# A change to a kernel

A Trainium2 kernel in raw Bass. Each change is traced through the code before it is run; then its result is given, and at the end why.

## The inputs

From the reference program:

~~~python
D_MODEL = 1024
BATCH = 1
SEQ = 512
DEPTH = 1
CHUNK = 64
Q_BLOCK = 128
NORM_EPS = 1e-6
MLA_HEADS = 8
MLA_Q_RANK = 384
MLA_KV_RANK = 256
MLA_NOPE = 64
MLA_ROPE = 32
MLA_QK_DIM = MLA_NOPE + MLA_ROPE
MLA_V = 64
ROPE_THETA = 10000.0
FOX_HEADS = 8
FOX_HEAD_DIM = 64
FOX_WIDTH = FOX_HEADS * FOX_HEAD_DIM
SSM_HEADS = 16
SSM_HEAD_DIM = 64
SSM_INNER = SSM_HEADS * SSM_HEAD_DIM
SSM_GROUPS = 2
SSM_STATE = 128
SSM_CONV = 4
SSM_XBC = SSM_INNER + 2 * SSM_GROUPS * SSM_STATE
D_FF = 2816
FFN_CONV = 3
N_BRANCH = 3
MLA_OUT = MLA_HEADS * MLA_V
MLA_IN = MLA_Q_RANK + MLA_KV_RANK + MLA_ROPE
FOX_IN = 3 * FOX_WIDTH + FOX_HEADS
SSM_IN = SSM_INNER + SSM_XBC + SSM_HEADS
GATE_IN = N_BRANCH * D_MODEL
D_IN = MLA_IN + FOX_IN + SSM_IN + GATE_IN
PLE_DIM = 256
BRANCH_WIDTH = D_MODEL // 2
N_BRANCH_2 = 4
SG_BLOCK = 128
SG_GROUPS = 4
SG_WIDTH = BRANCH_WIDTH
GLA_HEADS = 4
GLA_DK = 64
GLA_DV = BRANCH_WIDTH // GLA_HEADS
GLA_RANK = 16
GLA_TAU = 16.0
ATT_HEADS = 8
ATT_BAND = 9
def setup_inputs(seed=0):
    out = dict(first_inputs(seed))
    for name, value in second_inputs(seed + 1).items():
        if name != "x":
            out[name + "_2"] = value
    return out
def setup_inputs(seed=0):
    import zlib
    import numpy as np
    out = dict(_drawn_inputs(seed))
    spreads = {}
    factors = {'norm_mix_g': 3.041,
     'b_gate': 8.0,
     'mla_q_norm_g': 8.0,
     'mla_kv_norm_g': 8.0,
     'mla_q_gain': 8.0,
     'mla_k_gain': 8.0,
     'fox_q_gain': 8.0,
     'fox_k_gain': 8.0,
     'ssm_conv_b': 22.78,
     'ssm_D': 180.979,
     'ssm_norm_g': 20.242,
     'norm_ffn_g': 3.566,
     'ffn_conv_b': 7.219,
     'sg_ln_g_2': 42.073,
     'sg_ln_b_2': 172.765,
     'gla_b_a_2': 5.881,
     'gla_norm_g_2': 37.459,
     'conv_dw_b_2': 19.132,
     'conv_ln_g_2': 145.233,
     'conv_ln_b_2': 200.0,
     'b_gate_2': 29.6,
     'norm3_g_2': 200.0,
     'b_ple_gate_2': 200.0,
     'norm1_g_2': 2.783,
     'sg_b_2': 29.363,
     'gla_w_a2_2': 3.502,
     'att_rel_bias_2': 24.466,
     'norm2_g_2': 8.0,
     'p_2': 8.0,
     'w_ple_gate_2': 8.0,
     'w_ple_2': 8.0}
    for name, (base, spread) in spreads.items():
        noise = np.random.default_rng([zlib.crc32(name.encode()), seed]).standard_normal(out[name].shape)
        drawn = base * np.exp(spread * noise) if base else spread * noise
        out[name] = __import__('jax').numpy.asarray(drawn.astype(out[name].dtype))
    for name, factor in factors.items():
        out[name] = (out[name] * factor).astype(out[name].dtype)
    return out
~~~

## The kernel

This version passes the check below. Parts that the changes do not touch are left out, as marked.

~~~python
from contextlib import ExitStack
import numpy as np
import concourse.bass as bass
from concourse import mybir
F32 = mybir.dt.float32
F32R = mybir.dt.float32r
I32 = mybir.dt.int32
ALU = mybir.AluOpType
ACT = mybir.ActivationFunctionType
AX = mybir.AxisListType.X
P = 128
EPS = 1e-6
# ... lines 13 to 16 left out
def build(nc, A, out):
    S, DM = A["x"].shape[1:]
    NT = S // P
# ... lines 20 to 22 left out
    DQ = NOPE + ROPE
    HEADS = 8
    HD = 64
# ... lines 26 to 31 left out
    RING = 3
    SLAB = 256 * KT
    NB = 8
    STEPS = 4 * NT
# ... lines 36 to 43 left out
    first, second = ([(n, *x) for x in branch_order(4)] for n in range(2))
# ... lines 45 to 51 left out
    with ExitStack() as ctx:
        def sb(name, shape, dt=F32):
            return ctx.enter_context(nc.sbuf_tensor(name, shape, dt))
        def sem(name):
            return ctx.enter_context(nc.semaphore(name))
# ... lines 57 to 70 left out
        WH = sb("WH", [P, RING, SLAB], F32R)
        with ExitStack() as again:
            WL = again.enter_context(nc.sbuf_tensor("WL", [P, RING, SLAB], F32R))
        W = sb("W", [P, RING, SLAB])
# ... lines 75 to 131 left out
        def at(off, *shape, area=None):
            n = int(np.prod(shape))
            v = (arena if area is None else area)[:, off:off + n]
            if len(shape) == 1:
                return v
            names = "abcd"[:len(shape)]
            return v.rearrange(f"p ({' '.join(names)}) -> p {' '.join(names)}",
                               **{c: s for c, s in zip(names, shape)})
        def bc(ap, shape):
            return ap.to_broadcast(shape)
        pe_done = sem("pe_done")
        bank_free = [sem(f"bank_free{b}") for b in range(NB)]
        slab_in = [sem(f"slab_in{b}") for b in range(RING)]
        slab_hi = sem("slab_hi")
# ... lines 146 to 151 stand in the diff
        scalar_end = sem("scalar_end")
        vector_end = sem("vector_end")
        gpsimd_end = sem("gpsimd_end")
        consts = sem("consts")
# ... lines 156 to 255 left out
        def step_of(tags, step):
            j = step % STEPS
            return tags[step // STEPS], j, j // NT, j % NT
        def by_tile(*places):
            return [v[:, 0:2 * (t + 1) * P] for t, v in enumerate(places)]
        def heads_p():
            q = beside(2112, 1536)
            return by_tile(q[:, 0:256], q[:, 256:768], q[:, 768:1536], at(4608, 1024))
        def heads_pt():
            a, b = at(11840, 768), at(23552, 1792)
            return by_tile(a[:, 0:256], a[:, 256:768], b[:, 0:768], b[:, 768:1792])
        def band_p():
            q = at(18432, 2560)
            return by_tile(q[:, 0:256], q[:, 256:768], q[:, 768:1536], q[:, 1536:2560])
        def band_pt():
            q = at(0, 2560)
            return by_tile(q[:, 0:256], q[:, 256:768], q[:, 768:1536], q[:, 1536:2560])
# ... lines 273 to 304 left out
        slabs = []
# ... lines 306 to 313 left out
        TAPS_SLAB, LAST_TAPS = 10, 10
# ... lines 315 to 317 left out
        slab_of = {}
        def use(eng, name):
            eng.wait_ge(pe_done, DONE[name])
            return ps[HOME[name][0]]
        def freed(ins, name):
            ins.then_inc(bank_free[HOME[name][0]], 1)
        def taken(eng, name):
            eng.wait_ge(bank_free[HOME[name][0]], HOME[name][1] + 1)
# ... lines 326 to 337 left out
        def _(pe):
            parts = [0]
            def bank(name, counted=True, pinned=None, hold=False):
                if pinned is None:
                    pinned = ring.pop(0)
                    if not hold:
                        ring.append(pinned)
                HOME[name] = (pinned, uses[pinned])
                if counted:
                    DONE[name] = len(DONE) + 1
                slab_of[name] = len(slabs) - 1
                if uses[pinned]:
                    pe.wait_ge(bank_free[pinned], uses[pinned])
                uses[pinned] += 1
                return ps[pinned]
# ... lines 353 to 366 left out
            def gemm_f(name, w, kt, c0, tiles, src, n0=0, between=None):
                for c in range(tiles):
                    b = bank((name, n0 + c))
                    for k in range(kt):
                        sl = slice(c0 + c * P, c0 + (c + 1) * P)
                        mm = product(b[:, :], [x[:, k, sl] for x in w], src(k), k == 0, k == kt - 1)
                    mm.then_inc(pe_done, 1)
                    if between is not None and c == tiles // 2 - 1:
                        between()
            def gemm_t(name, w, kt, c0, n, src, half=0):
                for t in range(NT):
# ... lines 378 to 380 left out
                    mm.then_inc(pe_done, 1)
            def gemm_t_long(name, full, c0, src, half=0, k0=0, kn=None, between=None):
                kn = KT if kn is None else kn
                banks = []
                starts = list(range(kn % 4 - 4 if kn % 4 else 0, kn, 4))
                for ks in starts:
                    kt = ks + 4 - max(ks, 0)
                    ks = max(ks, 0)
                    w = slab(kt, 512, full[:, k0 + ks:k0 + ks + kt, c0:c0 + 512])
                    last_slab = ks + kt == kn
                    for t in range(NT):
                        if ks == 0:
                            banks.append(bank((name, t, half), counted=False, hold=between is not None))
                        for k in range(kt):
                            mm = product(banks[t][:, :], src(ks + k, t), [x[:, k, :] for x in w],
                                         ks + k == 0, last_slab and k == kt - 1)
                        if last_slab:
                            mm.then_inc(pe_done, 1)
                            DONE[name, t, half] = len(DONE) + 1
                        elif t == NT - 1:
                            mm.then_inc(slab_part, 1)
                            parts[0] += 1
                            release[-1] = (slab_part, parts[0])
                        if between is not None and ks == 0:
                            between(t)
                    if ks == 0:
                        ring.extend(b for b in range(NB) if b not in ring)
                for t in range(NT):
                    slab_of[name, t, half] = len(slabs) - 1
                slab_read()
# ... lines 411 to 424 left out
            def hnt(k, t):
# ... lines 426 to 432 left out
            def gemm_f_by_halves(name, w, tiles, between=None, arrived=None):
                banks = [bank((name, c), counted=False) for c in range(tiles)]
                for half in range(2):
                    if half == 1:
                        if between is not None:
                            between()
                        norm_half(1)
                    cols = slice(half * S // 2, (half + 1) * S // 2)
                    for k in range(KT):
                        if half == 0 and arrived is not None:
                            arrived(k)
                        normed(k, half)
                        for c in range(tiles):
                            mm = product(banks[c][:, cols], [x[:, k, c * P:(c + 1) * P] for x in w],
                                         [HH[:, k, cols], HL[:, k, cols]], k == 0, k == KT - 1)
                            if half == 1 and k == KT - 1:
                                mm.then_inc(pe_done, 1)
                                DONE[name, c] = len(DONE) + 1
            def pair(off, tiles):
# ... lines 452 to 457 left out
            def norm_half(half):
                tag, n, _ = norm_now
                pe.wait_ge(xn_ready, NT * n + 2 * half + 2)
                for i, ks in enumerate(NORM_BANKS):
                    b = bank((tag, half, i))
                    for j, k in enumerate(ks):
                        for t in range(2):
# ... lines 465 to 471 stand in the diff
                    tag, j, pair, t = step_of(tags, step)
                    for r in (2 * j, 2 * j + 1):
                        if turned(r) == r:
                            b, c = bank((tag, "PT", r)), 0
                        pe.wait_ge(odd_weights_ready if r % 2 else weights_ready, first + step + 1)
                        for kb in range(t + 1):
                            tr = pe.transpose(b[:, (c + kb) * P:(c + kb + 1) * P],
                                              weights(p, r)[:, kb * P:(kb + 1) * P], ident[:, :])
# ... lines 480 to 496 stand in the diff
                    taken(pe, (tag, "PT", turned(2 * j + 1)))
                    if t >= 2:
                        taken(pe, (tag, "PT", 2 * j))
                    for kb in range(t + 1):
                        for odd in range(2):
                            h = 2 * pair + odd
                            mm = pe.matmul(o[HD * odd:HD * odd + HD, t * P:(t + 1) * P],
                                           v(tag)[:, kb, h * HD:(h + 1) * HD],
                                           turned_weights(pts, 2 * j + odd)[:, kb * P:(kb + 1) * P],
                                           start=(kb == 0), stop=(kb == t))
# ... lines 507 to 513 stand in the diff
                        outputs(step - LAG - 2)
                        outputs(step - LAG - 1)
                    if beside_scores is not None:
                        beside_scores(step)
# ... lines 518 to 529 left out
            def turn_head(tag, which, h, src, d):
                b = bank((tag, which, h))
                for t in range(NT):
                    tr = pe.transpose(b[0:d, t * P:(t + 1) * P], src[:, t, h, 0:d], ident[:, :])
                tr.then_inc(pe_done, 1)
# ... lines 535 to 537 left out
            after_heads = [None]
            def pe_init():
# ... lines 540 to 543 left out
                pe.transpose(bank("gain")[:, 0:KT], rows[0:KT, 0, :], ident[0:KT, 0:KT]).then_inc(pe_done, 1)
            def pe_mla():
                def first_parameters():
                    pe.wait_ge(first_params_in, 16 * (len(first_params) - 1))
                    pe.transpose(bank(("par", 0))[:, 0:P], rows[:, 0, :], ident[:, :]).then_inc(pe_done, 1)
                def parameters():
                    pe.wait_ge(params_in, 16 * (len(place) - len(first_params)))
                    for j in range(1, NPAR):
                        b = bank(("par", j))
                        pe.transpose(b[:, 0:P], rows[:, j, :], ident[:, :]).then_inc(pe_done, 1)
# ... lines 554 to 566 left out
                for half in range(2):
# ... lines 568 to 570 left out
                    if half == 0:
# ... lines 572 to 576 left out
                        tr.then_inc(pe_done, 1)
# ... lines 578 to 584 left out
                        mm.then_inc(pe_done, 1)
# ... lines 586 to 589 left out
                full = A["w_in"][0].rearrange("(k p) n -> p k n", p=P)
                gemm_t_long("fq", full, 672, hnt)
                pe.wait_ge(heads_ready, 1)
                turn_heads("mla", "QT", at(7168, NT, HEADS, DQ), DQ)
                gemm_t_long("fk", full, 1184, hnt)
                pe.wait_ge(heads_ready, 2)
                turn_heads("mla", "KT", at(10240, NT, HEADS, DQ), DQ)
                pe.wait_ge(f_ready, 1)
                b = bank("FT")
# ... lines 599 to 602 left out
                tr.then_inc(pe_done, 1)
                gemm_t_long("fv", full, 1696, hnt)
                QT, KT_ = at(15360, HEADS, S), at(19456, HEADS, S)
                Qf, Kf = beside(0, NT, HEADS, 66), at(7168, NT, HEADS, 66)
                V = {"mla": at(13312, NT, 512), "fox": at(9280, NT, 512)}
                rows_of = {"mla": DQ, "fox": 66}
                def ready(tag, pair):
                    last = HEADS - 1 if tag == "mla" else 2 * pair + 1
                    taken(pe, (tag, "QT", last))
                    taken(pe, (tag, "KT", last))
                def turn_fox(step):
                    h, keys = divmod(step - NT, 2)
                    if 0 <= h < HEADS:
                        pe.wait_ge(heads_ready, 4)
                        if keys:
# ... lines 618 to 627 stand in the diff
                def turn_conv(c):
                    pe.wait_ge(act_ready, c + 1)
                    b = bank(("xtok", c))
                    src = acc[:, c % 3, :] if c < 8 else at(16384, 4, S)[:, c - 8, :]
                    for t in range(NT):
                        tr = pe.transpose(b[:, t * P:(t + 1) * P], src[:, t * P:(t + 1) * P], ident[:, :])
                    tr.then_inc(pe_done, 1)
                SS, EB = at(19456, S), at(25088, NT, P)
                gemm_t_long("z", full, 2216, hnt, 0, between=after_heads[0])
                gemm_t_long("z", full, 2728, hnt, 1)
                b = bank("ss")
# ... lines 639 to 641 left out
                tr.then_inc(pe_done, 1)
                b = bank("cdec")
# ... lines 644 to 646 left out
                mm.then_inc(pe_done, 1)
# ... lines 648 to 661 left out
                def yturn(t):
                    for half in range(2):
# ... lines 664 to 669 left out
                        tr.then_inc(pe_done, 1)
                for t in range(NT):
# ... lines 672 to 676 left out
                    mm.then_inc(pe_done, 1)
                    def arow(q):
                        b = bank(("ai", t, q))
                        pe.wait_ge(diagonals_ready, 4 * t + q + 1)
                        pe.matmul(b[:, :], split_at(25088, NT, P)[:, t, :], split_at(19456, S),
                                  start=True, stop=True).then_inc(pe_done, 1)
                    if t > 0:
                        taken(pe, ("up", t - 1, 1))
                        for g in range(2):
                            b = bank(("yo", t, g))
                            pe.matmul(b[:, :], BC[:, 2 + g, tok], St[:, g * 512:(g + 1) * 512],
                                      start=True, stop=True).then_inc(pe_done, 1)
                    if t < NT - 1:
                        for g in range(2):
# ... lines 691 to 693 left out
                            pe.matmul(b[:, :], Bt[:, t, g * P:(g + 1) * P], xw[:, g * 512:(g + 1) * 512],
                                      start=True, stop=True).then_inc(pe_done, 1)
# ... lines 696 to 699 left out
                    for q in range(4):
# ... lines 701 to 707 left out
                        if q % 2 == 1:
                            mm.then_inc(pe_done, 1)
# ... lines 710 to 756 left out
            def pe_wout(tag, name, need, off):
                mg = pair(off, KT)
                full = A[name][0].rearrange("(k p) n -> p k n", p=P)
# ... lines 760 to 765 left out
                for half in range(2):
                    gemm_t_long(tag, full, 512 * half, src, half)
            def pe_down(tag, name, k0, kn, need):
                full = A[name][0].rearrange("(k p) n -> p k n", p=P)
                ht = pair(0, kn)
# ... lines 771 to 776 left out
                for half in range(2):
                    gemm_t_long(tag, full, 512 * half, src, half, k0, kn)
# ... lines 779 to 787 left out
            def pe_band():
                for i, name in enumerate(("aq", "ak")):
                    for j in range(2):
                        c = 2576 + 512 * i + 256 * j
                        w = slab(KT, 256, win(c, c + 256, "w_in_2"))
# ... lines 793 to 806 stand in the diff
                gemm_f("gasm", w, KT, 0, 1, hn)
                slab_read()
                wa2, alr = at(25344, 256), at(22528, S)
                def decays(t):
                    if t == 0:
                        pe.wait_ge(decay_in, 16)
                        taken(pe, ("gasm", 0))
                        for c in range(2):
                            b = bank(("la", c))
                            pe.matmul(b[:, :], wa2[0:16, c * P:(c + 1) * P], alr[0:16, :],
                                      start=True, stop=True).then_inc(pe_done, 1)
                gemm_t_long("gv", full, 1536, hnt, between=decays)
# ... lines 819 to 827 left out
                for c in range(2):
                    b = bank(("kd", c))
                    for t in range(NT):
                        tr = pe.transpose(b[:, t * P:(t + 1) * P], kd[:, c, t * P:(t + 1) * P], ident[:, :])
                    tr.then_inc(pe_done, 1)
                column_sums("cvar", at(11776, S), 2)
                kz, v = at(16384, NT, 2, 256), at(14336, NT, 512)
                def updates(c0):
                    taken(pe, ("kd", 1))
                    taken(pe, ("gv", NT - 1, 0))
                    for c in range(c0, c0 + 4, 2):
                        two = [bank(("upd", c)), bank(("upd", c + 1))]
                        for pair in range(2):
                            for j in range(2):
# ... lines 842 to 845 left out
                                if pair == 1:
                                    mm.then_inc(pe_done, 1)
# ... lines 848 to 867 left out
                def outputs(t):
# ... lines 869 to 876 left out
                    mm.then_inc(pe_done, 1)
# ... lines 878 to 886 left out
                for t in range(NT):
                    pe.wait_ge(gla_out_ready, t + 1)
                    for k in range(4):
                        tr = pe.transpose(banks[k][:, t * P:(t + 1) * P], o[:, t, k * P:(k + 1) * P], ident[:, :])
                        if t == NT - 1:
                            tr.then_inc(pe_done, 1)
            def pe_sgu():
# ... lines 894 to 899 left out
                tr.then_inc(pe_done, 1)
# ... lines 901 to 907 left out
                for g in range(4):
# ... lines 909 to 912 left out
                    mm.then_inc(pe_done, 1)
# ... lines 914 to 922 left out
            def column_sums(name, src, nth):
                b = bank(name)
                pe.wait_ge(conv_added, nth)
                pe.matmul(b[:, :], ones[:, :], src, start=True, stop=True).then_inc(pe_done, 1)
# ... lines 927 to 934 left out
            def pe_ple():
                pt, pin = pair(0, 2), at(24576, NT, 256)
                full = A["w_ple_gate_2"][0].rearrange("(k p) n -> p k n", p=P)
                def beside(t):
                    if t == 1:
                        norm_half(1)
                    if t == 3:
                        pe.wait_ge(ple_in, 16)
                        for k in range(2):
# ... lines 944 to 946 left out
                            tr.then_inc(pe_done, 1)
# ... lines 948 to 950 left out
                for half in (1, 0):
                    for t in range(NT):
# ... lines 953 to 956 left out
                        mm.then_inc(pe_done, 1)
                slab_read()
                ws = [slab(4, 512, full[:, 0:4, 512:1024])]
                for t in range(NT):
# ... lines 961 to 965 left out
                    mm.then_inc(pe_done, 1)
                slab_read()
            program = {
                "init": lambda: (pe_init(), norm("n1", 0)), "mla": pe_mla,
# ... lines 970 to 973 left out
                "convin": pe_convin, "band": pe_band, "sgu": pe_sgu, "gla": pe_gla, "gates2": pe_gates2,
# ... lines 975 to 978 left out
            for s in stages:
                program[s]()
                stage_slabs.append(len(slabs) - 1)
                stage_done.append(len(DONE))
        @block.sync
        def _(sp):
            def parameters():
                sp.wait_ge(rows_zero, 1)
                for ap, start, n in place:
                    if start >= P:
                        sp.dma_start(rows[start % P:start % P + n, start // P, 0:ap.shape[1]], ap)\
                            .then_inc(params_in, 16)
                sp.dma_start(posi[:, :], A["positions"].rearrange("a (t p) -> p (a t)", p=P),
                              allow_slow_non_contiguous=True).then_inc(small_in, 16)
                sp.dma_start(qgr[:, :], A["mla_q_gain"][0, NOPE:DQ].partition_broadcast(P)).then_inc(small_in, 16)
                sp.dma_start(kgr[:, :], A["mla_k_gain"][0, NOPE:DQ].partition_broadcast(P)).then_inc(small_in, 16)
                sp.dma_start(drow[:, :], A["ssm_D"][0].partition_broadcast(P)).then_inc(small_in, 16)
                sp.dma_start(hb[32:32 + HEADS, 0:1], A["fox_b_f"].rearrange("l h -> h l"), allow_slow_non_contiguous=True).then_inc(small_in, 16)
                sp.dma_start(hb[96:96 + SH, 1:2], A["ssm_dt_bias"].rearrange("l h -> h l"), allow_slow_non_contiguous=True).then_inc(small_in, 16)
                sp.dma_start(hb[0:SH, 2:3], A["ssm_A_log"].rearrange("l h -> h l"), allow_slow_non_contiguous=True).then_inc(small_in, 16)
            sp.wait_ge(rows_zero, 1)
            ap, start, n = first_params[0]
# ... lines 1001 to 1010 stand in the diff
                if i == RING:
                    parameters()
                if i >= RING:
                    sp.wait_ge(*release[i - RING])
                dst = W[:, i % RING, 0:kt * cols].rearrange("p (k n) -> p k n", k=kt)
                c = 0
                for ap in pieces:
                    n = ap.shape[-1]
                    sp.dma_start(dst[:, :, c:c + n], ap).then_inc(slab_in[i % RING], 16)
                    c += n
            if STOP is None:
                dst = out[0].rearrange("(t p) d -> p t d", p=P)
                for t in range(NT):
                    sp.wait_ge(x_ready, NT + t + 1)
                    sp.dma_start(dst[:, t, :], X[:, t, :]).then_inc(out_done, 16)
                sp.wait_ge(out_done, 16 * NT)
        def boundary(eng, own, k):
            eng.drain().then_inc(own, 1)
            eng.wait_ge(pe_done, stage_done[k])
            for end in (scalar_end, vector_end, gpsimd_end):
                if end is not own:
                    eng.wait_ge(end, k + 1)
        @block.gpsimd
        def _(pool):
# ... lines 1035 to 1042 left out
            def pool_heads():
                causal = at(11328, S)
                use(pool, ("mla", "KT", HEADS - 1))
# ... lines 1046 to 1048 left out
                attention(0, 2 * STEPS, heads_p())
            def pool_init():
# ... lines 1051 to 1059 left out
                link(pool.affine_select(out=tri[:, :], in_=ones[:, :], compare_op=ALU.is_ge, fill=0.0,
                                        base=0, pattern=[[1, P]], channel_multiplier=-1))
                chunk_mask()
                for i in range(ROPE // 2):
# ... lines 1064 to 1069 stand in the diff
                xt, xw = at(12288, NT, DM), at(21504, DM)
                TS = at(19968, NT, P)
                HQ = [P, SH, HD]
                def hv(ap):
# ... lines 1074 to 1102 left out
            def attention(first, steps, p):
                for step in range(steps):
                    pool.wait_ge(sums_inverted, first + step + 1)
                    s = 2 * (step % STEPS) + 1
                    pool.tensor_scalar(weights(p, s), weights(p, s), rowinv[:, s:s + 1], None, ALU.mult)\
                        .then_inc(odd_weights_ready, 1)
# ... lines 1109 to 1133 left out
        def _(act):
            chain = [0]
            roots = [0]
            made = [0]
            def split(upto):
                while made[0] < min(upto + 1, len(slabs)):
                    j = made[0]
                    n = slabs[j][0] * slabs[j][1]
                    act.wait_ge(slab_in[j % RING], 16 * loaded(j))
                    act.activation(WH[:, j % RING, 0:n], W[:, j % RING, 0:n], ACT.Copy).then_inc(slab_hi, 1)
                    made[0] += 1
            def split_piece(j, q):
                assert made[0] == j
                n = slabs[j][0] * slabs[j][1] // 4
                sl = slice(q * n, q * n + n)
                act.wait_ge(slab_in[j % RING], 16 * loaded(j))
                ins = act.activation(WH[:, j % RING, sl], W[:, j % RING, sl], ACT.Copy)
                if q < 3:
                    ins.then_inc(slab_piece, 1)
                else:
                    ins.then_inc(slab_hi, 1)
                    made[0] += 1
            def result(name):
                split(slab_of[name] + 1)
                return use(act, name)
# ... lines 1159 to 1183 left out
            def act_norm(n, gain, tag=None):
                def evict(half, k0=0, k1=KT):
                    cols = slice(half * S // 2, (half + 1) * S // 2)
                    for k in range(k0, k1):
                        i, j = norm_bank(k)
                        b = use(act, (f"n{n + 1}", half, i))
                        act.activation(HH[:, k, cols], b[:, 256 * j:256 * j + 256], ACT.Copy,
                                       scale=pcol(gain, k)).then_inc(hi_ready, 1)
                if tag is None:
                    act.wait_ge(one_in, 1)
                    act.activation(hb[:, 7:8], hb[:, 7:8], ACT.Sqrt)
                    act.wait_ge(consts, 1)
                    act.wait_ge(x_in[0], 16)
                    first_square(0, 1)
# ... lines 1198 to 1208 stand in the diff
                        first_root(t)
                    split(1)
                    evict(1)
                    return
                act_only_splits(tag)
                act.activation(hb[:, 7:8], ones[:, 0:1], ACT.Sqrt)
                for t in range(NT):
                    if t == NT - 1:
                        evict(0)
# ... lines 1218 to 1220 left out
                evict(1)
            def attention(tags, first, p, pts, beside_scores=None):
                steps = len(tags) * STEPS
                for now in range(steps + LAG):
                    if now < steps:
                        tag, j, pair, t = step_of(tags, now)
                        for s in (2 * j, 2 * j + 1):
                            taken(act, (tag, "S", s))
                            act.activation(weights(p, s), weights(p, s), ACT.Exp, bias=rowneg[:, s:s + 1],
                                           scale=-1.0, accum_out=rowsum[:, s:s + 1]).then_inc(probs_ready, 1)
                    step = now - LAG
                    tag, j, pair, t = step_of(tags, step)
                    if step >= 0 and t >= 2:
                        if step >= 4:
                            act.wait_ge(pairs_out, first + step - 3)
                        for r in (2 * j, 2 * j + 1):
                            b = use(act, (tag, "PT", r))
                            freed(act.activation(turned_weights(pts, r), b[:, 0:(t + 1) * P], ACT.Copy), (tag, "PT", r))
                    if beside_scores is not None:
                        beside_scores(now)
# ... lines 1241 to 1246 left out
            def act_mla():
# ... lines 1248 to 1263 left out
                Q, K, V = at(7168, NT, HEADS, DQ), at(10240, NT, HEADS, DQ), at(13312, NT, HEADS, HD)
# ... lines 1265 to 1317 left out
                def beside_scores(step):
# ... lines 1319 to 1332 left out
            def act_ssm():
# ... lines 1334 to 1380 left out
                def scale(t):
                    act.wait_ge(ssm_rs, t + 1)
                    act.activation(xt[:, t, :], xt[:, t, :], ACT.Copy, scale=stat[:, t:t + 1]).then_inc(yn_ready, 1)
# ... lines 1384 to 1404 left out
            def rows_high(tag, n):
# ... lines 1406 to 1412 left out
                for k in range(kt):
                    act.activation(in_tiles(ys[:, k, :]), whole_row(tag, n, k), ACT.Copy).then_inc(hi_ready, 1)
            def gate_out(tag, n, kind, cc, j):
# ... lines 1416 to 1430 left out
                for c in cs:
                    split(slab_of[((tag, "b", n, cc), c)] + 1)
                    if n == count - 1:
                        k = 4 * cc + c
                        act.wait_ge(sum_ready, sums + k + 1)
                        act.activation(mg[:, k, :], MG[:, k, :], ACT.Copy).then_inc(hi_ready, 1)
# ... lines 1437 to 1453 left out
            def act_ffn1(i0, i1):
# ... lines 1455 to 1460 left out
                def high(i):
                    act.wait_ge(prod_ready, i + 1)
                    act.activation(hh[:, i - i0, :], p[:, i % 2, :], ACT.Copy).then_inc(hi_ready, 1)
                for i in range(i0, i1 + 2):
                    if i < i1:
                        for c in range(2):
                            b = result((("up", i), c))
                            if i >= 2:
                                act.wait_ge(acc_ready, n0 + 2 * (i - 2) + c + 1)
                            freed(act.activation(raw[:, i % 2, c, 2:2 + S], b[:, :], ACT.Copy), (("up", i), c))
# ... lines 1471 to 1476 left out
            def act_band():
                QT, KT_, V = at(8192, 4, S), at(10240, 4, S), at(12288, NT, 512)
                for name, dst, sc in (("aq", QT, -HD ** -0.5), ("ak", KT_, 1.0)):
                    for c in range(4):
# ... lines 1481 to 1490 stand in the diff
            def act_gla():
                b = result(("gasm", 0))
                freed(act.activation(at(22528, S)[0:16, :], b[0:16, :], ACT.Copy), ("gasm", 0))
                split(slab_of["gv", 0, 0])
# ... lines 1495 to 1504 left out
                for t in range(NT):
                    b = result(("gv", t, 0))
                    freed(act.activation(v[:, t, :], b[:, :], ACT.Copy), ("gv", t, 0))
# ... lines 1508 to 1517 left out
                for c in range(2):
                    b = result(("gqk", 2 + c))
                    freed(act.activation(kd[:, c, :], b[:, :], ACT.Copy), ("gqk", 2 + c))
# ... lines 1521 to 1600 left out
            def act_ple():
# ... lines 1602 to 1606 left out
                for k in range(2):
                    b = use(act, ("pT", k))
                    act.activation(pt[:, k, :], b[:, :], ACT.Copy).then_inc(hi_ready, 1)
# ... lines 1610 to 1636 left out
            program = {
                "init": lambda: (act_init(), act_norm(0, "mix_g")), "mla": act_mla,
# ... lines 1639 to 1642 left out
                "down1b": lambda: act_norm(2, "norm1", "dn1b"), "convin": act_convin, "band": act_band, "sgu": act_sgu,
# ... lines 1644 to 1655 left out
        def _(dve):
            chain = [0]
            roots = [0]
            made = [0]
            highs = [0]
            def split(upto):
# ... lines 1662 to 1668 stand in the diff
            pieces = [0]
            def split_piece(j, q, high_made=False):
# ... lines 1671 to 1681 stand in the diff
                    ins.then_inc(low_piece, 1)
                if q == 3:
                    ins.then_inc(slab_lo, 1)
                    made[0] += 1
            def result(name):
                split(slab_of[name] + 1)
                return use(dve, name)
# ... lines 1689 to 1754 left out
            def dve_norm(n, gain, tag=None):
# ... lines 1756 to 1770 left out
                def made(t):
# ... lines 1772 to 1780 left out
                    freed(dve.tensor_copy(par[:, 0:KT], b[:, 0:KT]), "gain")
# ... lines 1782 to 1807 left out
            def attention(tags, first, p, pts, mask, dst, beside_scores=None):
                steps = len(tags) * STEPS
                def least(step):
                    tag, j, pair, t = step_of(tags, step)
                    n = (t + 1) * P
                    for s in (2 * j, 2 * j + 1):
                        b = use(dve, (tag, "S", s))
                        if step >= 4:
                            was, i = step_of(tags, step - 4)[:2]
                            use(dve, (was, "PT", turned(2 * i + s % 2)))
                        freed(dve.tensor_tensor_reduce(out=weights(p, s), in0=b[:, 0:n],
                                                       in1=mask(tag, 2 * pair + s % 2)[:, S - n:S],
                                                       scale=1.0, scalar=3.0e38, op0=ALU.add, op1=ALU.min,
                                                       accum_out=rowneg[:, s:s + 1]), (tag, "S", s))
                def divide(step):
                    s = 2 * (step % STEPS)
                    dve.wait_ge(probs_ready, 2 * (first + step + 1))
                    dve.reciprocal(rowinv[:, s:s + 2], rowsum[:, s:s + 2]).then_inc(sums_inverted, 1)
                    dve.wait_ge(sums_inverted, first + step + 1)
                    dve.tensor_scalar(weights(p, s), weights(p, s), rowinv[:, s:s + 1], None, ALU.mult)\
                        .then_inc(weights_ready, 1)
                def copy_turned(step):
                    tag, j, pair, t = step_of(tags, step)
                    if t < 2:
                        b = use(dve, (tag, "PT", 2 * j))
                        if step >= 4:
                            dve.wait_ge(pairs_out, first + step - 3)
                        freed(dve.tensor_copy(pts[t], b[:, 0:2 * (t + 1) * P]), (tag, "PT", 2 * j))
                def output(step):
                    tag, j, pair, t = step_of(tags, step)
                    dve.wait_ge(pairs_out, first + step + 1)
                    b = ps[HOME[tag, "O", pair][0]]
                    src = backwards(b[:, :]) if tag == "band" else in_tiles(b[:, :])
                    freed(dve.tensor_copy(in_tiles(dst[tag][:, pair, :]), src), (tag, "O", pair))
                for now in range(steps + LAG + 2):
                    if now < steps:
                        least(now)
                    if 0 <= now - 1 < steps:
                        divide(now - 1)
                    if 0 <= now - LAG < steps:
                        copy_turned(now - LAG)
                    if now >= 2 * NT and now % NT == 0:
                        output(now - NT - 1)
                    if beside_scores is not None:
                        beside_scores(now)
# ... lines 1853 to 1882 left out
            def dve_mla():
                Q, K = at(7168, NT, HEADS, DQ), at(10240, NT, HEADS, DQ)
# ... lines 1885 to 1951 left out
                def beside_scores(step):
# ... lines 1953 to 1982 left out
            def dve_ssm():
# ... lines 1984 to 2075 left out
                for t in range(NT):
# ... lines 2077 to 2105 left out
                    if t < NT - 1:
                        for g in range(2):
                            sl = slice(g * 512, (g + 1) * 512)
# ... lines 2109 to 2125 left out
                    def diagonal(half):
                        sl = slice(half * 512, (half + 1) * 512)
# ... lines 2128 to 2195 left out
            def add(tag, t, half):
                b = result((tag, t, half))
                sl = slice(half * 512, (half + 1) * 512)
# ... lines 2199 to 2203 left out
            def dve_ffn1(i0, i1):
                raw, acc, p = at(12288, 2, 2, 516), at(14352, 2, 2, S), at(16400, 2, S)
                hh, hl = split_at(0, i1 - i0, S), split_at((i1 - i0) * S, i1 - i0, S)
                for i in range(i0, i1 + 2):
# ... lines 2208 to 2226 left out
                                          acc[:, (i - 1) % 2, 1, :], ALU.mult).then_inc(prod_ready, 1)
                    if i - 2 >= i0:
                        high()
                        dve.tensor_tensor(hl[:, i - 2 - i0, :], p[:, i % 2, :], plain(hh[:, i - 2 - i0, :]),
# ... lines 2231 to 2240 stand in the diff
                        taps(12)
                attention(("band",), 2 * STEPS, band_p(), band_pt(), lambda tag, h: bias[:, h, :],
                          {"band": at(4096, 4, S)}, beside_scores)
            def dve_gla():
                dve.tensor_scalar(stat2[:, 0:2], pcol("gla_b", 0, 2), -1.0, None, ALU.mult).then_inc(gate_bias_ready, 1)
                lv, la, cum, ke = at(20480, 2, S), at(21504, 2, S), at(2048, 2, S), at(3072, 2, S)
                taps(len(TAP_ORDER) - tapped[0] - LAST_TAPS)
# ... lines 2248 to 2251 left out
                for c in range(2):
                    for j in range(8):
                        sl = slice(64 * j, 64 * j + 64)
                        ins = dve.tensor_tensor_scan(cum[:, c, sl], bc(ones[:, 0:1], [P, 64]), la[:, c, sl], 0.0,
# ... lines 2256 to 2258 left out
                taps(LAST_TAPS)
# ... lines 2260 to 2374 left out
            def taps(n):
                glu, y = at(GLU, 4, 542), at(CONV, 4, S)
                for _ in range(n):
                    j, c = TAP_ORDER[tapped[0]]
                    w = pcol("dw_w", 4 * j + c)
                    if j == 0:
                        ins = dve.tensor_scalar(y[:, c, :], glu[:, c, 0:S], w, pcol("dw_b", c), ALU.mult, ALU.add)
                    else:
                        dve.wait_ge(dve_taps, TAP_ORDER.index((j - 1, c)) + 1)
                        ins = dve.scalar_tensor_tensor(y[:, c, :], glu[:, c, j:j + S], w, y[:, c, :],
                                                       ALU.mult, ALU.add)
                    ins.then_inc(dve_taps, 1)
                    tapped[0] += 1
# ... lines 2388 to 2421 left out
            def dve_ple():
# ... lines 2423 to 2434 left out
                def added(t, half):
                    sl = slice(half * 512, half * 512 + 512)
                    dve.tensor_tensor(X[:, t, sl], X[:, t, sl], g[:, half, t, :], ALU.add).then_inc(ple_added, 1)
# ... lines 2438 to 2499 left out
~~~

## The check

Each version is built for the chip and then run in the instruction-level simulator with its race detector on. The run must end, and the outputs must be finite and agree with the reference within bounds. A version can fail by a data race, a semaphore race, a deadlock, NaN or inf, wrong values, a read of memory that it has not written, or a refusal by the build. The simulator fills memory that was never written with NaN and refuses most reads of bytes that still belong to an earlier tile.

## Change 1, to the kernel above

~~~diff
--- before.py
+++ after.py
@@ -146,6 +146,7 @@
         slab_lo = sem("slab_lo")
         slab_piece = sem("slab_piece")
         low_piece = sem("low_piece")
+        first_high = sem("first_high")
         front_square = sem("front_square")
         hi_ready = sem("hi_ready")
         slab_part = sem("slab_part")
@@ -465,7 +466,18 @@
                             tr = pe.transpose(b[:, (2 * j + t) * P:(2 * j + t + 1) * P],
                                               at(XN, NT, DM)[:, 2 * half + t, k * P:(k + 1) * P], ident[:, :])
                     tr.then_inc(pe_done, 1)
-            def attention(tags, first, lhs, rhs, v, p, pts, ready, beside_scores=None):
+            def scores_by(tags, lhs, rhs, ready):
+                def scores(step):
+                    tag, j, pair, t = step_of(tags, step)
+                    n = (t + 1) * P
+                    if t == 0:
+                        ready(tag, pair)
+                    for odd in range(2):
+                        b = bank((tag, "S", 2 * j + odd))
+                        pe.matmul(b[:, 0:n], lhs(tag, 2 * pair + odd, t), rhs(tag, 2 * pair + odd, n),
+                                  start=True, stop=True).then_inc(pe_done, 1)
+                return scores
+            def attention(tags, first, scores, v, p, pts, beside_scores=None, made=0, values=None):
                 ring[:] = [b for b in ring if b != PAIR_BANK]
                 steps = len(tags) * STEPS
                 def turns(step):
@@ -480,17 +492,10 @@
                         c = t + 1
                         if r == 2 * j + 1 or t >= 2:
                             tr.then_inc(pe_done, 1)
-                def scores(step):
-                    tag, j, pair, t = step_of(tags, step)
-                    n = (t + 1) * P
-                    if t == 0:
-                        ready(tag, pair)
-                    for odd in range(2):
-                        b = bank((tag, "S", 2 * j + odd))
-                        pe.matmul(b[:, 0:n], lhs(tag, 2 * pair + odd, t), rhs(tag, 2 * pair + odd, n),
-                                  start=True, stop=True).then_inc(pe_done, 1)
                 def outputs(step):
                     tag, j, pair, t = step_of(tags, step)
+                    if step == 0 and values is not None:
+                        values()
                     if t == 0:
                         outs[0] = bank((tag, "O", pair), counted=False, pinned=PAIR_BANK)
                     o = outs[0]
@@ -507,7 +512,8 @@
                     mm.then_inc(pairs_out, 1)
                 outs = [None]
                 for step in range(steps):
-                    scores(step)
+                    if step >= made:
+                        scores(step)
                     if step >= LAG:
                         turns(step - LAG)
                     if step >= LAG + 2 and step % 2 == 1:
@@ -618,10 +624,10 @@
                             turn_head("fox", "KT", h, Kf, 66)
                         else:
                             turn_head("fox", "QT", h, Qf, 66)
-                after_heads[0] = attention(
-                    ("mla", "fox"), 0, lambda tag, h, t: QT[0:rows_of[tag], h, t * P:(t + 1) * P],
-                    lambda tag, h, n: KT_[0:rows_of[tag], h, 0:n], lambda tag: V[tag], heads_p(), heads_pt(),
-                    ready, turn_fox)
+                scores = scores_by(("mla", "fox"), lambda tag, h, t: QT[0:rows_of[tag], h, t * P:(t + 1) * P],
+                                   lambda tag, h, n: KT_[0:rows_of[tag], h, 0:n], ready)
+                after_heads[0] = attention(("mla", "fox"), 0, scores, lambda tag: V[tag], heads_p(), heads_pt(),
+                                           turn_fox)
             def pe_ssm():
                 acc = at(21512, 3, S)
                 full = A["w_in"][0].rearrange("(k p) n -> p k n", p=P)
@@ -793,14 +799,14 @@
                         gemm_f(name, w, KT, 0, 2, hn, 2 * j)
                         slab_read()
                 full = A["w_in_2"][0].rearrange("(k p) n -> p k n", p=P)
-                gemm_t_long("av", full, 3600, hnt)
                 QT, KT_ = at(8192, 4, S), at(10240, 4, S)
                 def part(h):
                     return slice(64 * (h % 2), 64 * (h % 2) + 64)
-                after_heads[0] = attention(
-                    ("band",), 2 * STEPS, lambda tag, h, t: QT[part(h), h // 2, t * P:(t + 1) * P],
-                    lambda tag, h, n: KT_[part(h), h // 2, 0:n], lambda tag: at(12288, NT, 512), band_p(), band_pt(),
-                    lambda tag, pair: taken(pe, ("av", NT - 1, 0)))
+                scores = scores_by(("band",), lambda tag, h, t: QT[part(h), h // 2, t * P:(t + 1) * P],
+                                   lambda tag, h, n: KT_[part(h), h // 2, 0:n], lambda tag, pair: taken(pe, ("ak", 3)))
+                gemm_t_long("av", full, 3600, hnt, between=lambda t: scores(t - 1) if t > 0 else None)
+                after_heads[0] = attention(("band",), 2 * STEPS, scores, lambda tag: at(12288, NT, 512), band_p(),
+                                           band_pt(), made=3, values=lambda: taken(pe, ("av", NT - 1, 0)))
             def pe_gla():
                 full = A["w_in_2"][0].rearrange("(k p) n -> p k n", p=P)
                 w = slab(KT, P, win(2560, 2560 + P, "w_in_2"))
@@ -1001,10 +1007,10 @@
             sp.dma_start(rows[start:start + n, 0, 0:ap.shape[1]], ap).then_inc(gain_in, 16)
             for i, (kt, cols, pieces) in enumerate(slabs):
                 if i == 1:
-                    sp.wait_ge(slab_in[0], 16)
                     xr = A["x"][0].rearrange("(t p) d -> p t d", p=P)
                     for t in range(2, NT):
                         sp.dma_start(X[:, t, :], xr[:, t, :]).then_inc(x_in[t], 16)
+                if i == 2:
                     for ap, start, n in first_params[1:]:
                         sp.dma_start(rows[start % P:start % P + n, start // P, 0:ap.shape[1]], ap)\
                             .then_inc(first_params_in, 16)
@@ -1064,6 +1070,11 @@
                     last = pool.memset(invf[:, i:i + 1], float(np.float32(1.0) / np.float32(
                         np.float32(10000.0) ** (np.float32(2 * i) / np.float32(ROPE)))))
                 last.then_inc(consts, 1)
+                n = slabs[0][0] * slabs[0][1] // 4
+                pool.wait_ge(slab_in[0], 16)
+                for q in range(4):
+                    sl = slice(q * n, q * n + n)
+                    pool.tensor_copy(WH[:, 0, sl], W[:, 0, sl]).then_inc(first_high, 1)
             def pool_ssm():
                 pool.memset(at(19456, S), 0.0).then_inc(pool_zero, 1)
                 pool.memset(at(20480, 2, 516)[:, :, 0:3], 0.0).then_inc(pool_zero, 1)
@@ -1198,11 +1209,9 @@
                     first_root(0)
                     act.wait_ge(front_square, 1)
                     first_root(1)
-                    for q in range(4):
-                        split_piece(0, q)
-                        if q == 0:
-                            taken(act, "gain")
-                        evict(0, 2 * q, 2 * q + 2)
+                    taken(act, "gain")
+                    evict(0)
+                    made[0] = 1
                     for t in range(2, NT):
                         act.wait_ge(x_in[t], 16)
                         first_square(t, t)
@@ -1481,10 +1490,12 @@
                         b = result((name, c))
                         src = backwards(b[:, :]) if name == "aq" else in_tiles(b[:, :])
                         freed(act.activation(in_tiles(dst[:, c, :]), src, ACT.Copy, scale=sc), (name, c))
-                for t in range(NT):
-                    b = result(("av", t, 0))
-                    freed(act.activation(V[:, t, :], b[:, :], ACT.Copy), ("av", t, 0))
+                split(slab_of["av", 0, 0])
                 def beside_scores(step):
+                    if step == 2:
+                        for t in range(NT):
+                            b = result(("av", t, 0))
+                            freed(act.activation(V[:, t, :], b[:, :], ACT.Copy), ("av", t, 0))
                     if 8 <= step < 12:
                         split_piece(slab_of["sv", 0, 0], step % 4)
                 attention(("band",), 2 * STEPS, band_p(), band_pt(), beside_scores)
@@ -1662,7 +1673,7 @@
                 while made[0] < min(upto + 1, len(slabs)):
                     j = made[0]
                     n = slabs[j][0] * slabs[j][1]
-                    dve.wait_ge(slab_hi, j + 1)
+                    dve.wait_ge(slab_hi, j)
                     dve.tensor_tensor(WL[:, j % RING, 0:n], W[:, j % RING, 0:n], plain(WH[:, j % RING, 0:n]),
                                       ALU.subtract).then_inc(slab_lo, 1)
                     made[0] += 1
@@ -1671,11 +1682,13 @@
                 assert made[0] == j
                 n = slabs[j][0] * slabs[j][1] // 4
                 sl = slice(q * n, q * n + n)
-                if q < 3 and not high_made:
+                if j == 0:
+                    dve.wait_ge(first_high, q + 1)
+                elif q < 3 and not high_made:
                     pieces[0] += 1
                     dve.wait_ge(slab_piece, pieces[0])
                 else:
-                    dve.wait_ge(slab_hi, j + 1)
+                    dve.wait_ge(slab_hi, j)
                 ins = dve.tensor_tensor(WL[:, j % RING, sl], W[:, j % RING, sl], plain(WH[:, j % RING, sl]),
                                         ALU.subtract)
                 if q < 3:
@@ -2231,10 +2244,13 @@
                                           ALU.subtract).then_inc(h_ready, 1)
             def dve_band():
                 bias = at(BIAS, HEADS, 512)
-                for i in range(slab_of["aq", 0], slab_of["av", NT - 1, 0] + 1):
+                for i in range(slab_of["aq", 0], slab_of["av", NT - 1, 0]):
                     split(i + 1)
                     taps(TAPS_SLAB)
                 def beside_scores(step):
+                    if step == 2:
+                        split(slab_of["av", NT - 1, 0] + 1)
+                        taps(TAPS_SLAB)
                     if 9 <= step < 13:
                         split_piece(slab_of["sv", 0, 0], (step - 1) % 4)
                     if step == STEPS + 1:
~~~

### Trace

1. The hunks in order.
- Semaphores: adds `first_high`.
- PE attention: `scores` moves into `scores_by`; `attention` gains `made` and `values`.
- PE outputs and loop: `values()` runs at step 0; `scores(step)` is skipped below `made`.
- MLA call: the same lambdas, now through `scores_by`.
- `pe_band`: `scores(0..2)` run between the "av" tiles, so "av" takes held banks. `ready` becomes `taken(("ak", 3))`, with `made=3`.
- SP: drops the wait on `slab_in[0]` before the x tiles; first parameters move to `i == 2`.
- `pool_init`: copies slab 0 from W to WH in four pieces.
- `act_norm`: no pieces of slab 0; `evict(0)` whole; `made[0] = 1`.
- `act_band`: `split(slab_of["av",0,0])`; the V copies move into `beside_scores(2)`.
- DVE `split` and `split_piece`: thresholds on `slab_hi` drop by one; slab 0 waits on `first_high`.
- `dve_band`: the last split and its taps move to `beside_scores(2)`.

2. PE attention refactor. For "mla"/"fox" the defaults are `made=0` and `values=None`, so `if step >= made` always holds and `ready` still runs at t == 0. The bank calls fall in the same sequence. `scores_by` uses its parameters plus `step_of`, `bank`, `pe`, `pe_done` and `P`. Closed.

3. SP. With i = 0 slab 0 is queued, with i = 1 x tiles 2 and 3 then slab 1, with i = 2 the parameters then slab 2. No other wait is present below `i >= RING`. Consumers of X have `act.wait_ge(x_in[t], 16)`, and PE waits for `first_params_in` at `16 * (len(first_params) - 1)`. `rows_zero` is awaited before the loop. The removed wait only paced traffic; each destination is distinct, and the x tiles, the parameters and the slabs use different semaphores. Closed.

4. Is slab 0 fully present when Pool reads it? Pool does `pool.wait_ge(slab_in[0], 16)`; ACT used `16 * loaded(0)`. These agree if slab 0 has one piece. The first slab's piece list is left out; the old SP wait was also 16. A 256-column slab of `w_in` is one contiguous range inside the 384 query columns, which would be one DMA. A small residual risk stays.

5. Pool piece sizes. If slab 0 is 8 x 256, n = 2048 // 4 = 512, covering 0:512 up to 1536:2048, the same slices as DVE's. Operands are SBUF F32 in and SBUF F32R out, with no PSUM. DVE for q = 0..3 waits for `first_high` 1, 2, 3, 4, then reads WH and W of that slice. Only Pool increments `first_high`, once per copy. The Trainium skill says a Pool completion increment fires once all eight cores have landed their writes. Closed.

6. `slab_hi` arithmetic. ACT sets `made[0] = 1` and `split(1)` makes slab 1, giving `slab_hi` = 1. DVE for j = 1 waits for 1. For a middle j = 20, slabs 1..20 give 20 increments and the wait is 20. Does DVE ever take slab 0 through `split`, where the wait would be 0? The calls inside `dve_norm` are left out; ACT's old pieces incremented `slab_piece` three times for slab 0, and the matching waits are in DVE's `split_piece`, so DVE takes it by pieces. `pieces[0]` is no longer advanced for j = 0, and ACT no longer increments `slab_piece` there: the counts agree.

7. Slot 0 reuse. Slab 3 enters W[:,0] after `release[0]`. PE's waits in `slab` are left out, but its products need the low half, whose last piece follows `first_high` 4, so Pool has finished with W and WH. ACT writes WH[:,0] for slab 3 only after `slab_in[0]` rises again. Pool's wait at 16 cannot be met by slab 3's increments for the same reason. Closed through that chain.

8. `act_norm` progress. `taken(act, "gain")` needs DVE's copy of the gain. DVE may run a slab 0 piece before it; that now needs only Pool and the DMA, not ACT. `evict(0)` gives eight `hi_ready` increments in k order as before. Pool increments `consts` before its slab wait, so ACT's `consts` wait is not delayed. No cycle.

9. Band banks. Slabs are aq 2, ak 2, av 2; call the last av slab L. Suppose the ring has 8 banks a..h. av0 holds a, av1 holds b, scores(0) use c, d; the ring is e f g h c d. av2 holds e, scores(1) use f, g; the ring is h c d f g. av3 holds h, scores(2) take c, d, waiting for `least(0)`. With 7 banks, av3 takes S0's bank, and scores(2) take S1's and S2's, waiting for `least(0)` and `least(1)`. Held banks are absent from the ring until the extend, so the open av accumulation is never overwritten; the Trainium skill makes `first_mm` act per bank, and these banks differ.

10. Does DVE reach `least(0)` and `least(1)` in time? Its loop ends at i = L-1 with `split(L)`, needing `slab_hi` = L. ACT's `split(slab_of["av",0,0])` covers L, since `gemm_t_long` rewrites `slab_of` to the last slab. Slab L loads after `release[L-3]`, the first ak slab, already read by PE before av. Then `least(0)` runs, and at now = 1 `least(1)` comes before `divide(0)`. PE proceeds.

11. Who frees the av banks? ACT at now = 2: exp(2) needs `least(2)`, hence scores(2), which PE issues within av's first slab. DVE before it runs only `divide(0)`, which needs exp(0). PE's second av slab needs the low half of L, already made in step 10. ACT then runs `result(("av", t, 0))`, splitting L+1 after `release[L-2]`, the second ak slab. PE's turns(0) may need av banks, and they are freed without DVE's `copy_turned(0)`. Should LAG be 2, DVE waits there for turns(0) before its own split of L+1, and turns(0) needs no L+1. No cycle for a LAG of 2 or 3; its value is left out.

12. QT and KT reads. Scores(0) wait for `taken(("ak", 3))`, which is the last of ACT's eight copies; the Trainium skill describes ACT as strict FIFO, so earlier copies precede it. V at 12288 is first read in `outputs(0)`, preceded by `taken(("av", 3, 0))`.

13. Weights writes. `least(0)` now writes 18432.. while PE still runs av, whose operands `hnt` survive to `pe_gla` after band_pt overwrites 0..2560, so they are not in that area. Whether they lie in 18432:20992 is excluded too, since `pe_gla` reads them after band_p is written. Earlier ACT uses are covered by ak3.

14. PAIR_BANK may serve S or av before the removal from the ring. `bank(..., pinned=PAIR_BANK)` waits for `uses`, met by `least` or by ACT at now = 2. `DONE` stays aligned: S numbers are given before the four av numbers, as the increments come.

15. The sv pieces: ACT and DVE both have made = L+2 after step 2, as before, so `assert made[0] == j` at steps 8 and 9 holds. Taps total is unchanged: one loop trip removed, one added at step 2.

16. Weighing. No fault is found. The riskiest new accesses are Pool's read of slab 0, closed by `pool.wait_ge(slab_in[0], 16)` if the slab is one DMA, and the early scores, closed by `taken(pe, ("ak", 3))` and the held banks. Unseen users of `slab_hi` are the remaining doubt. The forecast is a pass.

Verdict before the run: it passes the check (chance of passing: 82 in 100).

### Result

The version passed the check.

## Why change 1 passed

A near version failed with a semaphore race:

~~~text
SemaphoreRace: Activation (I-11388) increments semaphore 112:slab_hi from 1 to 2 and is not ordered after DVE (I-13512)'s wait for it >= 1, which can be met by Pool (I-11073) (incremented it to 1) and also by this update: on hardware the wait may pass after either.
~~~

From that version to this one:

~~~diff
--- before.py
+++ after.py
@@ -147,4 +147,5 @@
         slab_piece = sem("slab_piece")
         low_piece = sem("low_piece")
+        first_high = sem("first_high")
         front_square = sem("front_square")
         hi_ready = sem("hi_ready")
@@ -1074,5 +1075,5 @@
                 for q in range(4):
                     sl = slice(q * n, q * n + n)
-                    pool.tensor_copy(WH[:, 0, sl], W[:, 0, sl]).then_inc(slab_piece if q < 3 else slab_hi, 1)
+                    pool.tensor_copy(WH[:, 0, sl], W[:, 0, sl]).then_inc(first_high, 1)
             def pool_ssm():
                 pool.memset(at(19456, S), 0.0).then_inc(pool_zero, 1)
@@ -1673,5 +1674,5 @@
                     j = made[0]
                     n = slabs[j][0] * slabs[j][1]
-                    dve.wait_ge(slab_hi, j + 1)
+                    dve.wait_ge(slab_hi, j)
                     dve.tensor_tensor(WL[:, j % RING, 0:n], W[:, j % RING, 0:n], plain(WH[:, j % RING, 0:n]),
                                       ALU.subtract).then_inc(slab_lo, 1)
@@ -1682,9 +1683,11 @@
                 n = slabs[j][0] * slabs[j][1] // 4
                 sl = slice(q * n, q * n + n)
-                if q < 3 and not high_made:
+                if j == 0:
+                    dve.wait_ge(first_high, q + 1)
+                elif q < 3 and not high_made:
                     pieces[0] += 1
                     dve.wait_ge(slab_piece, pieces[0])
                 else:
-                    dve.wait_ge(slab_hi, j + 1)
+                    dve.wait_ge(slab_hi, j)
                 ins = dve.tensor_tensor(WL[:, j % RING, sl], W[:, j % RING, sl], plain(WH[:, j % RING, sl]),
                                         ALU.subtract)
~~~

The delicate place is the handover of slab 0's high half from ACT to Pool. `pool.tensor_copy(WH[:, 0, sl], W[:, 0, sl]).then_inc(first_high, 1)` keeps it right: in the printed code only Pool raises `first_high` and only ACT raises `slab_hi` and `slab_piece`.

The near version used `.then_inc(slab_piece if q < 3 else slab_hi, 1)`. Pool's fourth piece raised `slab_hi` to 1, and ACT's first whole slab raised it from 1 to 2. DVE's last piece of slab 0 waited for `j + 1` = 1. ACT no longer makes slab 0 and waits for neither Pool's copy nor DVE's wait, so on hardware ACT's increment could arrive first and release DVE before Pool's piece was in WH. The message names exactly these parties: Activation, DVE's wait for >= 1, and Pool. The rule that decides the case comes from the message: a wait must not be one that either of two unordered increments can meet.

In the passing version slab 0 waits on `first_high` 1, 2, 3 and 4. For later slabs ACT alone gives `slab_hi` the value j once slab j is made, so `dve.wait_ge(slab_hi, j)` is exact. In the near version `slab_piece` had two writers too; no message names it.

The trace in hindsight. The forecast was right. Steps 5 and 6 decided it: "Only Pool increments `first_high`", and slabs 1..20 give `slab_hi` 20, matching the wait for j. Neither states that increments of `slab_hi` by two engines, ordered neither with each other nor after the wait, would be a race, and step 16 ranks the slab 0 load and the early scores as riskier. The recounts hold: pieces of 512, banks c and d for step 2's scores, eight ACT copies, made = L+2.

Steps 4, 6, 7, 8, 11, 13 and 15 rest partly on left-out lines: the piece count, DVE's calls, PE's slab waits, LAG, the area of `hnt` and the sv slabs. The pass settles in the simulator that 16 suffices for slab 0 and that the early scores neither deadlock nor race.

To carry over. When part of a producer's work moves to another engine, check that each semaphore it raised still has one incrementing engine, with every increment on a compute instruction, or that each increment a wait does not count is ordered after that wait or after the increments it counts, and recount every threshold on it. Correct totals alone do not stop an unordered increment from meeting the wait.
